# A change to a kernel

A Trainium2 kernel in raw Bass. Each change is traced through the code before it is run; then its result is given, and at the end why.

## The inputs

From the reference program:

~~~python
D_MODEL = 2048
BATCH = 1
SEQ = 256
DEPTH = 1
MIX_WIDTH = D_MODEL
RWKV_WIDTH = MIX_WIDTH // 2
RWKV_HEAD_DIM = 64
RWKV_HEADS = RWKV_WIDTH // RWKV_HEAD_DIM
DECAY_LORA = max(32, int(round(1.8 * RWKV_WIDTH ** 0.5 / 32)) * 32)
AAA_LORA = max(32, int(round(1.8 * RWKV_WIDTH ** 0.5 / 32)) * 32)
GATE_LORA = max(32, int(round(0.6 * RWKV_WIDTH ** 0.8 / 32)) * 32)
RWKV_COLS = 3 * RWKV_WIDTH + DECAY_LORA + AAA_LORA + GATE_LORA
DIFF_WIDTH = MIX_WIDTH - RWKV_WIDTH
DIFF_HEAD_DIM = 64
DIFF_V_DIM = 2 * DIFF_HEAD_DIM
DIFF_HEADS = DIFF_WIDTH // DIFF_V_DIM
DIFF_COLS = 3 * DIFF_WIDTH
IN_COLS = RWKV_COLS + DIFF_COLS
D_FF = 4 * D_MODEL
ROPE_THETA = 10000.0
Q_BLOCK = 128
LN_EPS = 1e-5
RWKV_GN_EPS = 64e-5
SUBLN_EPS = 1e-5
DEEPNORM_ALPHA = (2 * DEPTH) ** 0.25
DEEPNORM_BETA = (8 * DEPTH) ** -0.25
kernel_name = "hymba_rwkv7_diffattn_deepnorm"
~~~

The reference program's inputs, by name, type and shape:

~~~text
x: float32 [1, 256, 2048]
positions: int32 [1, 256]
w_in: float32 [1, 2048, 6432]
mu_shift: float32 [1, 3360]
rwkv_w0: float32 [1, 1024]
rwkv_w_up: float32 [1, 64, 1024]
rwkv_a0: float32 [1, 1024]
rwkv_a_up: float32 [1, 64, 1024]
rwkv_g_up: float32 [1, 160, 1024]
rwkv_k_k: float32 [1, 1024]
rwkv_k_a: float32 [1, 1024]
rwkv_r_k: float32 [1, 16, 64]
rwkv_gn_gain: float32 [1, 1024]
rwkv_gn_bias: float32 [1, 1024]
diff_lambda_q1: float32 [1, 64]
diff_lambda_k1: float32 [1, 64]
diff_lambda_q2: float32 [1, 64]
diff_lambda_k2: float32 [1, 64]
diff_subln_gain: float32 [1, 128]
w_out: float32 [1, 2048, 2048]
ln1_gain: float32 [1, 2048]
ln1_bias: float32 [1, 2048]
w_ff1: float32 [1, 2048, 8192]
w_ff2: float32 [1, 8192, 2048]
ln2_gain: float32 [1, 2048]
ln2_bias: float32 [1, 2048]
~~~

## The kernel

This version passes the check below. Parts that the changes do not touch are left out, as marked.

~~~python
import math
from contextlib import ExitStack
import numpy as np
import concourse.bass as bass
from concourse import mybir
ALU = mybir.AluOpType
ACT = mybir.ActivationFunctionType
F32 = mybir.dt.float32
F32R = mybir.dt.float32r
I32 = mybir.dt.int32
AX_X = mybir.AxisListType.X
P = 128
D = 2048
S = 256
TT_ = S // P
DFF = 4 * D
RW = D // 2
HD = 64
NB = RW // P
DH = 8
KT = D // P
C = 64
NC = S // C
LORA_W, LORA_A, LORA_G = 64, 64, 160
RCOLS = 3 * RW + LORA_W + LORA_A + LORA_G
ALPHA = 2.0 ** 0.25
LAMBDA_INIT = 0.8 - 0.6 * math.exp(-0.3 * 0)
LN_EPS, GN_EPS, SUB_EPS = 1e-5, 64e-5, 1e-5
DECAY = math.exp(-0.5)
NEG = -1e30
UNITS = 32
SLAB = 2048
G_LORA, N_LORA = 0, 3
G_KRV = G_LORA + N_LORA
N_KRV = 12
G_QK = G_KRV + 2 * N_KRV
N_QK = 8
G_VD = G_QK + 2 * N_QK
G_OUT = G_VD + 8
G_FF1 = G_OUT + KT
N_FF1 = DFF // 256
G_FF2 = G_FF1 + 2 * N_FF1
G_END = G_FF2 + DFF // P
NST, NHL = 4, 2
V_MU, V_KK, V_KA, V_RK, V_A0, V_GG, V_GB, V_SG, V_INVF, V_SIGN, V_GNEPS, V_SUBEPS, V_LNEPS = (
    0, 27, 35, 43, 51, 59, 67, 75, 76, 77, 78, 79, 80)
V_IN = 81
V_OMMU, V_OMKA, V_G08 = 81, 108, 116
V_ALL = 120
C_SU, C_IU, C_SL, C_ID, C_BD, C_ONE = 0, 128, 256, 384, 512, 640
C_SMALL = 768
C_LEV, C_M1T = 768, 768 + 6 * 128
C_ATT = C_M1T + 128
C_ALL = C_ATT + 384
# ... lines 55 to 74 left out
def build(nc, t):
    ctx = ExitStack()
    with ctx:
        BASE, SL_BYTES = 16512, 8192
        SMALL = BASE + 25 * SL_BYTES
        def at(name, slot, shape, dtype=F32, byte=0):
            return nc.alloc_sbuf_tensor_at(name, shape, dtype, offset=BASE + slot * SL_BYTES + byte)
        def small(name, col, shape, dtype=F32):
            return nc.alloc_sbuf_tensor_at(name, shape, dtype, offset=SMALL + 4 * col)
        def sem(name):
            return ctx.enter_context(nc.semaphore(name))
# ... lines 86 to 88 left out
        acthi = at("acthi", 8, [P, KT, S], F32R)
        actlo = at("actlo", 10, [P, KT, S], F32R)
        wup = at("wup", 12, [65, RW])
        aup = at("aup", 12, [P, RW], byte=4096)
        sig = at("sig", 13, [P, TT_, RW])
        kr = at("kr", 14, [P, NB, TT_, 2, P])
        e2 = at("e2", 16, [P, NB, S])
        bt = at("bt", 17, [P, NB, S])
        krv = at("krv", 18, [P, 3 * NB, S])
        ki = at("ki", 21, [P, NB, S])
        qk = at("qk", 22, [P, 2 * DH, S])
        xstage = at("xstage", 22, [P, KT, S])
        vd = at("vd", 24, [P, TT_, RW])
        cosb = at("cosb", 24, [P, S])
        sinb = at("sinb", 24, [P, S], byte=1024)
        angt = [at(f"angt{i}", 24, [P, S], byte=2048 + 1024 * i) for i in range(3)]
        posi = at("posi", 24, [P, S], I32, byte=5120)
        rot = [at(f"rot{i}", 12, [P, 2, S], byte=2048 * i) for i in range(2)]
        sqt = at("sqt", 13, [P, 2, S])
        inv = at("inv", 13, [P, 2, S], byte=2048)
        rkt_ = at("rkt_", 13, [P, 2, S], byte=4096)
# ... lines 110 to 120 left out
        AT = at("AT", 8, [P, 16, P])
        TM = at("TM", 9, [P, 16, P])
        XM = at("XM", 10, [P, 16, P])
# ... lines 124 to 143 left out
        cst = small("cst", 0, [P, C_SMALL])
        vec = small("vec", 768, [P, V_ALL])
# ... lines 146 to 159 left out
        ps = ctx.enter_context(nc.psum_tensor("ps", [P, 8, 512], F32))
        s_stage = [sem(f"stage_loaded{i}") for i in range(NST)]
        s_hi, s_lo, s_used = sem("hi_ready"), sem("lo_ready"), sem("slab_used")
        s_free, s_mix = sem("acc_free"), sem("mix_scaled")
        s_x = [sem(f"x_loaded{i}") for i in range(4)]
        s_xhi, s_xlo = sem("act_hi_ready"), sem("act_lo_ready")
        s_cst, s_pos, s_attc, s_levc, s_gup = (
            sem("consts_loaded"), sem("positions_loaded"), sem("attention_consts_loaded"),
            sem("level_masks_loaded"), sem("gate_up_loaded"))
        s_ln1c, s_ln2c, s_xres, s_out = (
            sem("ln1_vectors_loaded"), sem("ln2_vectors_loaded"), sem("x_reloaded"), sem("output_stored"))
        s_vec, s_lup = sem("vectors_ready"), sem("lora_weights_loaded")
        s_lora, s_z, s_sig = sem("lora_activated"), sem("decay_logits"), sem("decay_sigmoid")
        s_item, s_itemd, s_gam = sem("rate_or_cumsum"), sem("rate_or_cumsum_done"), sem("chunk_decay_kept")
        s_ang, s_sin, s_tab = sem("angle_step"), sem("sines_ready"), sem("rotary_tables_ready")
        s_rotc, s_rotm, s_rotd = sem("rot_copied"), sem("rot_multiplied"), sem("rotary_done")
        s_sq, s_ss, s_nrm = sem("kk_squares"), sem("kk_sums"), sem("kk_norms")
        s_ew = sem("elementwise_step")
        s_rk, s_bon, s_kk, s_pl = sem("bonus_terms"), sem("bonus_sums"), sem("kk_ready"), sem("pool_step")
        s_vdc = sem("v_copied")
        s_lamd = sem("lambda_step")
        s_lame = sem("lambda_exps")
        s_sc, s_smd, s_exp, s_at, s_atc, s_o, s_oc = (
# ... lines 183 to 205 left out
        def col(v, n=0):
            return vec[:, v + n:v + n + 1]
        def vcol(v, blk):
            return vec[:, bass.ds(blk + v, 1)]
        def over(ap, n):
            return ap.unsqueeze(1).broadcast_to([ap.shape[0], n, ap.shape[1]])
        def f(ap):
            return ap.bitcast(F32)
        SU, IU, ID = cst[:, C_SU:C_SU + P], cst[:, C_IU:C_IU + P], cst[:, C_ID:C_ID + P]
        BD, ONE = cst[:, C_BD:C_BD + P], cst[:, C_ONE:C_ONE + P]
        M1, M1T = levc[:, 0, :], levc[:, 6, :]
        def banks(a, n=2, lo=0, hi=512):
            return ps[:, a:a + n, lo:hi]
        def units(g):
            return [(hp * 4 + b2 * 2 + a, hp, 2 * g + b2, a) for hp in range(2) for b2 in range(2) for a in range(TT_)]
        def quad(s):
            return [(4 * s + j, P * j, s % 2, 2 * (s // 2) + j // 2, j % 2) for j in range(4)]
        def TTm(u):
            return TTh[u // 16][:, u % 16, :]
        def unit(b, hp, a):
            return (b // 2) * 8 + hp * 4 + (b % 2) * 2 + a
        STEPS = [(half, lev, s) for half in range(2) for lev in range(6) for s in range(4)]
        PER_HEAD = len(STEPS) // DH
        def setups(n):
            return sum(lev == 0 for _, lev, _ in STEPS[:n + 1])
        def updates(n):
            return n + 1 - setups(n)
        def hr(hp):
            return slice(HD * hp, HD * hp + HD)
        def tok(a):
            return slice(P * a, P * a + P)
        @block.sync
        def _(sp):
            sp.dma_start(cst[:, :], t["consts"][:, 0:C_SMALL]).then_inc(s_cst, 16)
            sp.dma_start(vec[:, 0:V_IN], t["vecs"]).then_inc(s_cst, 16)
            for j in range(4):
                sp.dma_start(xstage[:, 4 * j:4 * j + 4, :], t["xT"][:, 4 * j:4 * j + 4, :]).then_inc(s_x[j], 16)
            def slab(n, k, src):
                if not (isinstance(n, int) and n < NST):
                    sp.wait_ge(s_lo, n - (NST - 1))
                sp.dma_start(stage[k % NST][:, :], src).then_inc(s_stage[k % NST], 16)
            def slabs(base, first, last, src):
                with sp.Fori(first, last) as i:
                    for k in range(4):
                        slab(i * 4 + (base + k), base + k, src[bass.ds(i * 4 + k, 1), :, :])
            for g in range(4):
                slab(g, g, t["w_in"][g])
                if g == 1:
                    sp.dma_start(wup[:, :], t["w_up"]).then_inc(s_lup, 16)
                    sp.dma_start(aup[64:128, :], t["a_up"]).then_inc(s_lup, 16)
                    sp.dma_start(posi[:, :], t["positions"].partition_broadcast(P)).then_inc(s_pos, 16)
            slabs(4, 0, (G_OUT - 4) // 4, t["w_in"][4:, :, :])
            for g in range(G_OUT // 4 * 4, G_OUT):
                slab(g, g, t["w_in"][g])
            sp.wait_ge(s_lo, G_OUT)
            sp.dma_start(amask[:, :], t["consts"][:, C_ATT:C_ATT + 3 * P]).then_inc(s_attc, 16)
            for j in range(4):
                sp.dma_start(lamv[:, j, :], t["lam"][j:j + 1, :].partition_broadcast(P)).then_inc(s_attc, 16)
            sp.dma_start(levc[:, :, :], t["consts"][:, C_LEV:C_LEV + 7 * P].rearrange("p (l q) -> p l q", l=7)
                         ).then_inc(s_levc, 16)
            sp.wait_ge(s_sp, 2 * (NC - 1))
            sp.dma_start(gup[:, :, :], t["g_up"]).then_inc(s_gup, 16)
            sp.wait_ge(s_y, 4)
            for g in range(G_OUT, G_OUT + 4):
                slab(g, g, t["w_out"][g - G_OUT])
            sp.dma_start(xres[:, :, :], t["x"].rearrange("(a p) d -> p a d", p=P)).then_inc(s_xres, 16)
            sp.dma_start(gain1[:, :], t["ln1_gain"].partition_broadcast(P)).then_inc(s_ln1c, 16)
            sp.dma_start(bias1[:, :], t["ln1_bias"].partition_broadcast(P)).then_inc(s_ln1c, 16)
            slabs(G_OUT + 4, 0, KT // 4 - 1, t["w_out"][4:, :, :])
            slabs(G_FF1, 0, N_FF1 // 2, t["w_ff1"])
            sp.dma_start(gain2[:, :], t["ln2_gain"].partition_broadcast(P)).then_inc(s_ln2c, 16)
            sp.dma_start(bias2[:, :], t["ln2_bias"].partition_broadcast(P)).then_inc(s_ln2c, 16)
            slabs(G_FF2, 0, DFF // P // 4, t["w_ff2"])
            for a in range(TT_):
                sp.wait_ge(s_lnd, TT_ + a + 1)
                sp.dma_start(t["out"][a * P:(a + 1) * P, :], xres[:, a, :]).then_inc(s_out, 16)
            sp.wait_ge(s_out, 16 * TT_)
        @block.tensor
        def _(pe):
            def mm(out, lhsT, rhs, start=True, stop=True):
                return pe.matmul(out, lhsT, rhs, start=start, stop=stop, skip_group_check=True)
            def halves_ready(g):
                pe.wait_ge(s_hi, g + 1)
                pe.wait_ge(s_lo, g + 1)
            def chunk(b0, g, k0, width=256, slabs=2):
                kts = SLAB // width
                for s in range(slabs):
                    w = (k0 + s) % NHL
                    halves_ready(g + s)
                    for j in range(kts):
                        k = s * kts + j
                        for fb in range(width // P):
                            acc = ps[:, b0 + fb, 0:S]
                            cols = slice(j * width + fb * P, j * width + fb * P + P)
                            mm(acc, whi[w][:, cols], acthi[:, k, :], start=(k == 0), stop=False)
                            mm(acc, whi[w][:, cols], actlo[:, k, :], start=False, stop=False)
                            last = mm(acc, wlo[w][:, cols], acthi[:, k, :], start=False, stop=(k == KT - 1))
                    last.then_inc(s_used, 1)
            def rows(g, k0, n, first, last_):
                w, h = k0 % NHL, n % 2
                halves_ready(g)
                for a in range(TT_):
                    for q in range(4):
# ... lines 309 to 311 left out
                        mm(acc, slo[h][:, tok(a)], whi[w][:, cols], start=False, stop=False)
                        last = mm(acc, shi[h][:, tok(a)], wlo[w][:, cols], start=False, stop=last_)
                last.then_inc(s_used, 1)
            pe.wait_ge(s_xlo, 4)
            chunk(0, 0, 0)
            chunk(2, 2, 2, width=128, slabs=1)
            pe.wait_ge(s_cst, 32)
            pe.wait_ge(s_lup, 32)
            pe.wait_ge(s_lora, 1)
            pe.wait_ge(s_vec, 1)
            for a in range(TT_):
                for q in range(2):
                    mm(ps[:, 4 + 2 * a + q, :], wt[:, tok(a)], wup[:, 512 * q:512 * q + 512]).then_inc(s_z, 1)
            for n in range(2 * NB):
                b, bk = n % NB, 4 + n % 4
# ... lines 327 to 330 left out
                if n < NB:
                    mm(ps[:, bk, 0:S], aup[64:128, P * b:P * b + P], wa[64:128, :]).then_inc(s_item, 1)
                else:
                    for a in range(TT_):
                        last = mm(ps[:, bk, 256 * a:256 * a + 256], sig[:, a, P * b:P * b + P],
                                  cst[:, C_SU:C_SU + 2 * P])
                    last.then_inc(s_item, 1)
            with pe.Fori(0, N_KRV // 2) as i:
                for k in range(2):
                    pe.wait_ge(s_free, i * 2 + (k + 1))
                    chunk(2 * k, i * 4 + (G_KRV + 2 * k), G_KRV + 2 * k)
            with pe.Fori(0, N_QK // 2) as i:
                for k in range(2):
                    pe.wait_ge(s_free, i * 2 + (N_KRV + k + 1))
                    chunk(2 * k, i * 4 + (G_QK + 2 * k), G_QK + 2 * k)
                    pe.wait_ge(s_sq, i * 2 + (k + 1))
                    mm(ps[:, 4 + k, 0:S], BD, sqt[:, k, :]).then_inc(s_ss, 1)
                    pe.wait_ge(s_rk, i * 2 + (k + 1))
                    mm(ps[:, 6 + k, 0:S], BD, rkt_[:, k, :]).then_inc(s_bon, 1)
            for m in range(2):
                pe.wait_ge(s_free, 2 + N_KRV + N_QK - 1 + m)
                for s in range(4):
                    g = G_VD + 4 * m + s
                    halves_ready(g)
# ... lines 355 to 386 left out
            def level_x(n):
                half, lev, s = STEPS[n]
                bk = 2 * (n % 3)
                if n >= 3:
                    if STEPS[n - 3][1]:
                        pe.wait_ge(s_upd, updates(n - 3))
                    else:
                        pe.wait_ge(s_xm, n - 2)
                if lev == 0:
                    for u, o, hp, b, a in quad(4 * half + s):
                        mm(ps[:, bk, o:o + P], kr[hr(hp), b, a, 0, :], bt[hr(hp), b, tok(a)])
                        last = mm(ps[:, bk + 1, o:o + P], bt[hr(hp), b, tok(a)], kr[hr(hp), b, a, 0, :])
                else:
                    if lev == 1:
                        pe.wait_ge(s_init, setups(n - 4))
                    for u, o, hp, b, a in quad(4 * half + s):
                        last = mm(ps[:, bk, o:o + P], AT[:, u % 16, :], TM[:, u % 16, :])
                last.then_inc(s_px, 1)
            def level_t(n):
# ... lines 406 to 414 left out
                last.then_inc(s_ptx, 1)
            pe.wait_ge(s_rotd, N_QK)
            pe.wait_ge(s_vdc, 4)
            pe.wait_ge(s_pl, 4 * NB)
            level_x(0)
            for n in range(len(STEPS)):
                if n + 1 < len(STEPS):
# ... lines 422 to 512 left out
            def mean(g):
                pe.wait_ge(s_yc, g + 1)
                mm(ps[:, g, :], BD, yf[:, 2 * g:2 * g + 2, :]).then_inc(s_mean, 1)
            def var(g):
                pe.wait_ge(s_gsq, g + 1)
                mm(ps[:, g, :], BD, gsq[:, 2 * g:2 * g + 2, :]).then_inc(s_var, 1)
# ... lines 519 to 574 left out
            NF = DFF // P
# ... lines 576 to 589 left out
        def _(act):
            def A(out, in_, func, **kw):
                return act.activation(out, in_, func, **kw)
            def hi(g, k0):
                act.wait_ge(s_stage[k0 % NST], (g - k0) * 4 + 16 * (k0 // NST + 1))
                if not (isinstance(g, int) and g < 2):
                    act.wait_ge(s_used, g - 1)
                A(whi[k0 % NHL][:, :], stage[k0 % NST][:, :], ACT.Copy).then_inc(s_hi, 1)
            def split(src, g, n, h):
                act.wait_ge(s_used, g - 1)
                A(shi[h][:, :], src, ACT.Copy).then_inc(s_ahi, 1)
            for j in range(4):
                act.wait_ge(s_x[j], 16)
                A(acthi[:, 4 * j:4 * j + 4, :], xstage[:, 4 * j:4 * j + 4, :], ACT.Copy).then_inc(s_xhi, 1)
                if j == 1:
                    hi(0, 0)
            hi(1, 1)
            hi(2, 2)
            act.wait_ge(s_vec, 1)
            act.wait_ge(s_used, 2)
            A(wa[:, :], ps[:, 0, 0:S], ACT.Copy, scale=col(V_OMMU, 24))
            A(sg[0][:, :], ps[:, 1, 0:S], ACT.Copy, scale=col(V_OMMU, 25)).then_inc(s_mix, 1)
            hi(3, 3)
            act.wait_ge(s_free, 1)
            A(wt[0:64, :], wa[0:64, :], ACT.Tanh).then_inc(s_lora, 1)
            act.wait_ge(s_used, 3)
# ... lines 616 to 622 left out
            for n in range(2 * NB):
                b, bk = n % NB, 4 + n % 4
                act.wait_ge(s_item, n + 1)
                if n < NB:
                    A(bt[:, b, :], ps[:, bk, 0:S], ACT.Sigmoid, bias=col(V_A0, b)).then_inc(s_itemd, 1)
                else:
                    A(kr[:, b, :, :, :].rearrange("p a e q -> p (a e q)"), ps[:, bk, :], ACT.Exp, scale=-DECAY)
                    A(e2[:, b, :].rearrange("p (a q) -> p a q", a=TT_),
                      ps[:, bk, :].rearrange("p (a e q) -> p a e q", a=TT_, e=2)[:, :, 1, :],
                      ACT.Exp, scale=DECAY).then_inc(s_itemd, 1)
            act.wait_ge(s_ang, 9)
            A(sinb[:, :], angt[0][:, :], ACT.Sin).then_inc(s_sin, 1)
            A(cosb[:, :], angt[2][:, :], ACT.Sin).then_inc(s_sin, 1)
            with act.Fori(0, N_KRV // 2) as i:
                for k in range(2):
                    k0 = G_KRV + 2 * k
                    hi(i * 4 + (k0 + 1), k0 + 1)
                    hi(i * 4 + (k0 + 2), k0 + 2)
                    act.wait_ge(s_used, i * 4 + (k0 + 2))
                    for fb in range(2):
                        blk = i * 4 + (2 * k + fb)
                        last = A(krv[:, bass.ds(blk, 1), :].squeeze(1), ps[:, 2 * k + fb, 0:S], ACT.Copy,
                                 scale=vcol(V_OMMU, blk))
                    last.then_inc(s_mix, 1)
            with act.Fori(0, N_QK // 2) as i:
                for k in range(2):
                    k0 = G_QK + 2 * k
                    b = i * 2 + k
                    hi(i * 4 + (k0 + 1), k0 + 1)
                    act.wait_ge(s_free, 2 + N_KRV)
                    A(sqt[:, k, :], krv[:, bass.ds(b, 1), :].squeeze(1), ACT.Square, scale=vcol(V_KK, b)
                      ).then_inc(s_sq, 1)
                    hi(i * 4 + (k0 + 2), k0 + 2)
                    act.wait_ge(s_used, i * 4 + (k0 + 2))
                    for j in range(4):
                        o, s = 32 * j, 32 * (j ^ 1)
                        last = A(rot[k][o:o + 32, :, :], ps[s:s + 32, 2 * k:2 * k + 2, 0:S], ACT.Copy)
                    last.then_inc(s_rotc, 1)
                    act.wait_ge(s_ss, b + 1)
                    A(inv[:, k, :], ps[:, 4 + k, 0:S], ACT.Sqrt).then_inc(s_nrm, 1)
            for m in range(2):
                g = G_VD + 4 * m
                for s in range(1, 5):
                    if g + s < G_OUT:
                        hi(g + s, g + s)
                act.wait_ge(s_used, g + 4)
                act.wait_ge(s_rotd, N_QK)
                for a in range(TT_):
                    A(vd[:, a, 512 * m:512 * m + 512], ps[:, 2 * m + a, :], ACT.Copy).then_inc(s_vdc, 1)
# ... lines 672 to 761 left out
            NF = DFF // P
# ... lines 763 to 773 left out
        def _(dve):
            TTn, TS, STT = dve.tensor_tensor, dve.tensor_scalar, dve.scalar_tensor_tensor
            def lo(g, k0):
                dve.wait_ge(s_hi, g + 1)
                if not (isinstance(g, int) and g < 2):
                    dve.wait_ge(s_used, g - 1)
                TTn(wlo[k0 % NHL][:, :], stage[k0 % NST][:, :], f(whi[k0 % NHL][:, :]), ALU.subtract
                    ).then_inc(s_lo, 1)
            def mix(out, acc, mu):
                return STT(out[:, 1:S], acc[:, 0:S - 1], mu, out[:, 1:S], ALU.mult, ALU.add)
            dve.wait_ge(s_cst, 32)
            dve.memset(wt[64:65, :], 1.0)
            TS(vec[:, V_OMMU:V_OMMU + 27], vec[:, V_MU:V_MU + 27], -1.0, 1.0, ALU.mult, ALU.add)
            TS(vec[:, V_OMKA:V_OMKA + 8], vec[:, V_KA:V_KA + 8], -1.0, 1.0, ALU.mult, ALU.add)
            TS(vec[:, V_G08:V_G08 + 1], vec[:, V_SG:V_SG + 1], 1.0 - LAMBDA_INIT, None, ALU.mult).then_inc(s_vec, 1)
            for j in range(4):
                dve.wait_ge(s_xhi, j + 1)
                TTn(actlo[:, 4 * j:4 * j + 4, :], xstage[:, 4 * j:4 * j + 4, :], f(acthi[:, 4 * j:4 * j + 4, :]),
                    ALU.subtract).then_inc(s_xlo, 1)
            for g in range(3):
                lo(g, g)
            dve.wait_ge(s_mix, 1)
            mix(wa, ps[:, 0, :], col(V_MU, 24))
            mix(sg[0], ps[:, 1, :], col(V_MU, 25)).then_inc(s_free, 1)
            lo(3, 3)
            dve.wait_ge(s_mix, 2)
            mix(sg[1], ps[:, 2, :], col(V_MU, 26)).then_inc(s_free, 1)
            dve.wait_ge(s_pos, 16)
            MAGIC = 1.5 * 2 ** 23
            n = 0
# ... lines 804 to 815 left out
            dve.wait_ge(s_ang, 8)
            STT(angt[2][:, :], angt[0][:, :], -1.0, angt[0][:, :], ALU.mult, ALU.max).then_inc(s_tab, 1)
            dve.wait_ge(s_tab, 1)
            TS(angt[2][:, :], angt[2][:, :], -1.0, math.pi / 2, ALU.mult, ALU.add).then_inc(s_ang, 1)
            dve.wait_ge(s_sin, 1)
            TS(sinb[:, :], sinb[:, :], col(V_SIGN), None, ALU.mult).then_inc(s_tab, 1)
            dve.wait_ge(s_itemd, 16)
            dve.tensor_copy(gam[:, :, :].rearrange("p b c -> p (b c)").rearrange("p (m c) -> p m c", c=2),
                            kr[:, :, :, 1, C - 1::C].rearrange("p b a c -> p (b a) c")).then_inc(s_gam, 1)
            with dve.Fori(0, N_KRV // 2) as i:
                for k in range(2):
                    k0 = G_KRV + 2 * k
                    lo(i * 4 + (k0 + 1), k0 + 1)
                    lo(i * 4 + (k0 + 2), k0 + 2)
                    dve.wait_ge(s_mix, i * 2 + (k + 3))
                    for fb in range(2):
                        blk = i * 4 + (2 * k + fb)
                        out = krv[:, bass.ds(blk, 1), 1:S].squeeze(1)
                        last = STT(out, ps[:, 2 * k + fb, 0:S - 1], vcol(V_MU, blk), out, ALU.mult, ALU.add)
                    last.then_inc(s_free, 1)
            dve.wait_ge(s_tab, 2)
            dve.wait_ge(s_sin, 2)
            dve.wait_ge(s_gam, 1)
            dve.wait_ge(s_free, 2 + N_KRV)
            with dve.Fori(0, N_QK // 2) as i:
                for k in range(2):
                    k0 = G_QK + 2 * k
                    b = i * 2 + k
                    def at_b(x, o=0):
                        return x[:, bass.ds(b + o, 1), :].squeeze(1)
                    K, R, V = at_b(krv), at_b(krv, NB), at_b(krv, 2 * NB)
                    lo(i * 4 + (k0 + 1), k0 + 1)
                    E = i * 10 + 5 * k
                    TS(at_b(ki), at_b(bt), vcol(V_KA, b), vcol(V_OMKA, b), ALU.mult, ALU.add).then_inc(s_ew, 1)
                    dve.wait_ge(s_ew, E + 1)
                    TTn(at_b(ki), K, at_b(ki), ALU.mult).then_inc(s_ew, 1)
                    dve.wait_ge(s_ew, E + 2)
                    STT(rkt_[:, k, :], R, vcol(V_RK, b), at_b(ki), ALU.mult, ALU.mult).then_inc(s_rk, 1)
                    rt = kr[:, bass.ds(b, 1), :, 1, :].squeeze(1)
                    TTn(rt, rt, R.rearrange("p (a q) -> p a q", a=TT_), ALU.mult).then_inc(s_ew, 1)
                    lo(i * 4 + (k0 + 2), k0 + 2)
                    dve.wait_ge(s_rotc, b + 1)
                    TTn(rot[k][:, :, :], rot[k][:, :, :], over(sinb[:, :], 2), ALU.mult).then_inc(s_rotm, 1)
                    out = qk[:, bass.ds(b * 2, 2), :]
                    TTn(out, ps[:, 2 * k:2 * k + 2, 0:S], over(cosb[:, :], 2), ALU.mult).then_inc(s_free, 1)
                    dve.wait_ge(s_rotm, b + 1)
                    dve.wait_ge(s_free, b + (2 + N_KRV + 1))
                    TTn(out, out, rot[k][:, :, :], ALU.add).then_inc(s_rotd, 1)
                    dve.wait_ge(s_nrm, b + 1)
                    TS(inv[:, k, :], inv[:, k, :], 1e-12, None, ALU.max).then_inc(s_ew, 1)
                    dve.wait_ge(s_ew, E + 4)
                    dve.reciprocal(inv[:, k, :], inv[:, k, :]).then_inc(s_ew, 1)
                    dve.wait_ge(s_ew, E + 5)
                    STT(K, K, vcol(V_KK, b), inv[:, k, :], ALU.mult, ALU.mult).then_inc(s_kk, 1)
                    dve.wait_ge(s_bon, b + 1)
                    TTn(R, V, ps[:, 6 + k, 0:S], ALU.mult).then_inc(s_kk, 1)
            for g in range(G_VD + 1, G_OUT):
                lo(g, g)
            dve.wait_ge(s_attc, 80)
            for j in range(2):
                dve.tensor_tensor_reduce(lamt[:, j, :], lamv[:, 2 * j, :], lamv[:, 2 * j + 1, :], 1.0, 0.0,
                                         ALU.mult, ALU.add, lam[:, j:j + 1]).then_inc(s_lamd, 1)
            dve.wait_ge(s_lame, 1)
            TTn(lam[:, 2:3], lam[:, 1:2], lam[:, 0:1], ALU.subtract).then_inc(s_lamd, 1)
            dve.wait_ge(s_lamd, 3)
            TS(lam[:, 3:4], lam[:, 2:3], LAMBDA_INIT, None, ALU.subtract).then_inc(s_lamd, 1)
# ... lines 882 to 920 left out
            def level_x(n):
                half, lev, s = STEPS[n]
                bk, u, uh = 2 * (n % 3), slice(4 * s, 4 * s + 4), TTh[half]
                ab = ps[:, bk, :].rearrange("p (u q) -> p u q", q=P)
                bb = ps[:, bk + 1, :].rearrange("p (u q) -> p u q", q=P)
                dve.wait_ge(s_px, n + 1)
                if lev == 0:
                    STT(TM[:, u, :], ab, -1.0, over(M1, 4), ALU.mult, ALU.mult)
                    STT(uh[:, u, :], bb, -1.0, over(M1T, 4), ALU.mult, ALU.mult)
                    TTn(AT[:, u, :], bb, over(SU, 4), ALU.mult).then_inc(s_xm, 1)
                else:
                    TTn(XM[:, u, :], ab, over(levc[:, lev, :], 4), ALU.mult).then_inc(s_xm, 1)
# ... lines 933 to 1018 left out
            def split(src, n, h, used):
                dve.wait_ge(s_ahi, n + 1)
                if used is not None:
                    dve.wait_ge(s_used, used)
                TTn(slo[h][:, :], src, f(shi[h][:, :]), ALU.subtract).then_inc(s_alo, 1)
# ... lines 1024 to 1074 left out
            NF = DFF // P
# ... lines 1076 to 1081 left out
            for k in range(NF - 4, NF - 1):
                lo(G_FF2 + k + 1, G_FF2 + k + 1)
                split(hid[:, k + 1, :], KT + k + 1, (k + 1) % 2, G_FF2 + k)
            dve.wait_ge(s_used, G_END)
            dve.wait_ge(s_ln2c, 32)
            layer_norm(1, gain2, bias2)
        @block.gpsimd
        def _(pool):
            PT = pool.tensor_tensor
            with pool.Fori(0, NB) as b:
                def at_b(x):
                    return x[:, bass.ds(b, 1), :].squeeze(1)
                kk, bb, kb_, e = at_b(krv), at_b(bt), at_b(ki), at_b(e2)
                kt = kr[:, bass.ds(b, 1), :, 0, :].squeeze(1)
                pool.wait_ge(s_kk, b * 2 + 1)
                PT(kt, kt, kk.rearrange("p (a q) -> p a q", a=TT_), ALU.mult).then_inc(s_pl, 1)
                PT(bb, bb, kk, ALU.mult).then_inc(s_pl, 1)
                pool.wait_ge(s_pl, b * 4 + 2)
                PT(bb, bb, e, ALU.mult).then_inc(s_pl, 1)
                PT(kb_, kb_, e, ALU.mult).then_inc(s_pl, 1)
            for q in range(8):
                u = slice(4 * (q % 4), 4 * (q % 4) + 4)
                n = STEPS.index((q // 4, 0, q % 4))
                pool.wait_ge(s_xm, n + 1)
                PT(TM[:, u, :], TM[:, u, :], over(ID, 4), ALU.add)
                tt = TTh[q // 4][:, u, :]
                PT(tt, tt, over(ID, 4), ALU.add).then_inc(s_init, 1)
            for c in range(3):
                if c == 0:
                    pool.wait_ge(s_tr, 4)
                if c == 2:
                    pool.wait_ge(s_upd, updates(len(STEPS) - 1))
                PT(gm[c][:, :, :], over(BD, NB), gam[:, :, c:c + 1].broadcast_to([P, NB, P]), ALU.mult
                   ).then_inc(s_gm, 1)
OUT_SHAPE = (1, S, D)
def layout(inputs):
    a = {k: np.asarray(v) for k, v in inputs.items()}
    w_in = a["w_in"][0]
    def cut(w, c0, width, slabs):
        piece = w[:, c0:c0 + width].reshape(slabs, KT // slabs, P, width)
        return piece.transpose(0, 2, 1, 3).reshape(slabs, P, -1)
    slabs = [cut(w_in, 3 * RW, 256, 2), cut(w_in, RCOLS - P, P, 1)]
    for base in (RW, 0, 2 * RW):
        slabs += [cut(w_in, base + 256 * j, 256, 2) for j in range(RW // 256)]
    slabs += [cut(w_in, RCOLS + 256 * j, 256, 2) for j in range(2 * RW // 256)]
    slabs += [cut(w_in, RCOLS + 2 * RW + 512 * j, 512, 4) for j in range(2)]
    ff1 = np.concatenate([cut(a["w_ff1"][0], 256 * j, 256, 2) for j in range(N_FF1)])
    def blocks(v):
        return np.asarray(v).reshape(-1, P).T
    mu = a["mu_shift"][0]
    inv_freq = np.float32(10000.0) ** (-np.arange(0, HD, 2, dtype=np.float32) / np.float32(HD))
    vecs = np.concatenate([
# ... lines 1134 to 1138 left out
        np.tile(inv_freq, 4).reshape(P, 1).astype(np.float32),
        np.tile(np.repeat(np.array([-1.0, 1.0], np.float32), 32), 2).reshape(P, 1),
        np.full((P, 1), GN_EPS, np.float32), np.full((P, 1), SUB_EPS, np.float32),
        np.full((P, 1), LN_EPS, np.float32)], axis=1)
# ... lines 1143 to 1157 left out
def kernel(**inputs):
# ... lines 1159 to 1162 left out
    t = {n: nc.dram_tensor(n, a.shape, mybir.dt.from_np(a.dtype), kind="ExternalInput").ap()
         for n, a in arrays.items()}
    t["out"] = nc.dram_tensor("out", (S, D), F32, kind="ExternalOutput").ap()
# ... lines 1166 to 1169 left out
~~~

## The check

Each version is built for the chip and then run in the instruction-level simulator with its race detector on. The run must end, and the outputs must be finite and agree with the reference within bounds. A version can fail by a data race, a semaphore race, a deadlock, NaN or inf, wrong values, a read of memory that it has not written, or a refusal by the build. The simulator fills memory that was never written with NaN and refuses most reads of bytes that still belong to an earlier tile. The race detector takes semaphore waits and drains, with what follows from them, as order. Queue order serves between TensorE's matmuls and transposes, except in the row-tile case below; on another engine it does not order a compute instruction's write after an earlier compute instruction's read, whatever the distance. It also counts as data races, when nothing orders them, two engines on one PSUM bank and 32-partition quadrant, reads included; two matmuls from different row tiles of one tiling mode into one bank and quadrant; and two Pool instructions in which different Q7 cores both read or both write the same 16 partitions, the cores being counted from each operand's start partition. A wait on an engine's compute instruction covers its earlier compute instructions. Most reads of SBUF or PSUM bytes last written under another tensor's name are refused, padding included.

## Change 1, to the kernel above

~~~diff
--- before.py
+++ after.py
@@ -31,11 +31,11 @@
 UNITS = 32
 SLAB = 2048
 G_LORA, N_LORA = 0, 3
-G_KRV = G_LORA + N_LORA
-N_KRV = 12
-G_QK = G_KRV + 2 * N_KRV
+G_MIX = G_LORA + N_LORA
 N_QK = 8
-G_VD = G_QK + 2 * N_QK
+N_MIX = 3 * RW // 256 + N_QK
+PER = 5
+G_VD = G_MIX + 2 * N_MIX
 G_OUT = G_VD + 8
 G_FF1 = G_OUT + KT
 N_FF1 = DFF // 256
@@ -103,7 +103,7 @@
         sinb = at("sinb", 24, [P, S], byte=1024)
         angt = [at(f"angt{i}", 24, [P, S], byte=2048 + 1024 * i) for i in range(3)]
         posi = at("posi", 24, [P, S], I32, byte=5120)
-        rot = [at(f"rot{i}", 12, [P, 2, S], byte=2048 * i) for i in range(2)]
+        rot = at("rot", 12, [P, 2, S])
         sqt = at("sqt", 13, [P, 2, S])
         inv = at("inv", 13, [P, 2, S], byte=2048)
         rkt_ = at("rkt_", 13, [P, 2, S], byte=4096)
@@ -168,6 +168,7 @@
             sem("level_masks_loaded"), sem("gate_up_loaded"))
         s_ln1c, s_ln2c, s_xres, s_out = (
             sem("ln1_vectors_loaded"), sem("ln2_vectors_loaded"), sem("x_reloaded"), sem("output_stored"))
+        s_vecl = sem("vectors_loaded")
         s_vec, s_lup = sem("vectors_ready"), sem("lora_weights_loaded")
         s_lora, s_z, s_sig = sem("lora_activated"), sem("decay_logits"), sem("decay_sigmoid")
         s_item, s_itemd, s_gam = sem("rate_or_cumsum"), sem("rate_or_cumsum_done"), sem("chunk_decay_kept")
@@ -176,6 +177,7 @@
         s_sq, s_ss, s_nrm = sem("kk_squares"), sem("kk_sums"), sem("kk_norms")
         s_ew = sem("elementwise_step")
         s_rk, s_bon, s_kk, s_pl = sem("bonus_terms"), sem("bonus_sums"), sem("kk_ready"), sem("pool_step")
+        s_bonv = sem("bonus_ready")
         s_vdc = sem("v_copied")
         s_lamd = sem("lambda_step")
         s_lame = sem("lambda_exps")
@@ -236,10 +238,6 @@
             return slice(P * a, P * a + P)
         @block.sync
         def _(sp):
-            sp.dma_start(cst[:, :], t["consts"][:, 0:C_SMALL]).then_inc(s_cst, 16)
-            sp.dma_start(vec[:, 0:V_IN], t["vecs"]).then_inc(s_cst, 16)
-            for j in range(4):
-                sp.dma_start(xstage[:, 4 * j:4 * j + 4, :], t["xT"][:, 4 * j:4 * j + 4, :]).then_inc(s_x[j], 16)
             def slab(n, k, src):
                 if not (isinstance(n, int) and n < NST):
                     sp.wait_ge(s_lo, n - (NST - 1))
@@ -248,12 +246,20 @@
                 with sp.Fori(first, last) as i:
                     for k in range(4):
                         slab(i * 4 + (base + k), base + k, src[bass.ds(i * 4 + k, 1), :, :])
-            for g in range(4):
-                slab(g, g, t["w_in"][g])
-                if g == 1:
-                    sp.dma_start(wup[:, :], t["w_up"]).then_inc(s_lup, 16)
-                    sp.dma_start(aup[64:128, :], t["a_up"]).then_inc(s_lup, 16)
-                    sp.dma_start(posi[:, :], t["positions"].partition_broadcast(P)).then_inc(s_pos, 16)
+            def x_piece(j):
+                sp.dma_start(xstage[:, 4 * j:4 * j + 4, :], t["xT"][:, 4 * j:4 * j + 4, :]).then_inc(s_x[j], 16)
+            x_piece(0)
+            slab(0, 0, t["w_in"][0])
+            for j in range(1, 4):
+                x_piece(j)
+            slab(1, 1, t["w_in"][1])
+            sp.dma_start(vec[:, 0:V_IN], t["vecs"]).then_inc(s_vecl, 16)
+            slab(2, 2, t["w_in"][2])
+            sp.dma_start(wup[:, :], t["w_up"]).then_inc(s_lup, 16)
+            sp.dma_start(aup[64:128, :], t["a_up"]).then_inc(s_lup, 16)
+            sp.dma_start(cst[:, :], t["consts"][:, 0:C_SMALL]).then_inc(s_cst, 16)
+            slab(3, 3, t["w_in"][3])
+            sp.dma_start(posi[:, :], t["positions"].partition_broadcast(P)).then_inc(s_pos, 16)
             slabs(4, 0, (G_OUT - 4) // 4, t["w_in"][4:, :, :])
             for g in range(G_OUT // 4 * 4, G_OUT):
                 slab(g, g, t["w_in"][g])
@@ -287,13 +293,15 @@
             def halves_ready(g):
                 pe.wait_ge(s_hi, g + 1)
                 pe.wait_ge(s_lo, g + 1)
-            def chunk(b0, g, k0, width=256, slabs=2):
+            def chunk(b0, g, k0, width=256, slabs=2, first=False):
                 kts = SLAB // width
                 for s in range(slabs):
                     w = (k0 + s) % NHL
                     halves_ready(g + s)
                     for j in range(kts):
                         k = s * kts + j
+                        if first and k % 4 == 0:
+                            pe.wait_ge(s_xlo, k // 4 + 1)
                         for fb in range(width // P):
                             acc = ps[:, b0 + fb, 0:S]
                             cols = slice(j * width + fb * P, j * width + fb * P + P)
@@ -312,10 +320,9 @@
                         mm(acc, slo[h][:, tok(a)], whi[w][:, cols], start=False, stop=False)
                         last = mm(acc, shi[h][:, tok(a)], wlo[w][:, cols], start=False, stop=last_)
                 last.then_inc(s_used, 1)
-            pe.wait_ge(s_xlo, 4)
-            chunk(0, 0, 0)
+            chunk(0, 0, 0, first=True)
             chunk(2, 2, 2, width=128, slabs=1)
-            pe.wait_ge(s_cst, 32)
+            pe.wait_ge(s_cst, 16)
             pe.wait_ge(s_lup, 32)
             pe.wait_ge(s_lora, 1)
             pe.wait_ge(s_vec, 1)
@@ -335,20 +342,20 @@
                         last = mm(ps[:, bk, 256 * a:256 * a + 256], sig[:, a, P * b:P * b + P],
                                   cst[:, C_SU:C_SU + 2 * P])
                     last.then_inc(s_item, 1)
-            with pe.Fori(0, N_KRV // 2) as i:
-                for k in range(2):
-                    pe.wait_ge(s_free, i * 2 + (k + 1))
-                    chunk(2 * k, i * 4 + (G_KRV + 2 * k), G_KRV + 2 * k)
-            with pe.Fori(0, N_QK // 2) as i:
-                for k in range(2):
-                    pe.wait_ge(s_free, i * 2 + (N_KRV + k + 1))
-                    chunk(2 * k, i * 4 + (G_QK + 2 * k), G_QK + 2 * k)
-                    pe.wait_ge(s_sq, i * 2 + (k + 1))
-                    mm(ps[:, 4 + k, 0:S], BD, sqt[:, k, :]).then_inc(s_ss, 1)
-                    pe.wait_ge(s_rk, i * 2 + (k + 1))
-                    mm(ps[:, 6 + k, 0:S], BD, rkt_[:, k, :]).then_inc(s_bon, 1)
+            with pe.Fori(0, NB // 4) as i:
+                for jj in range(2):
+                    for c in range(PER):
+                        m, k0 = PER * jj + c, G_MIX + 2 * (PER * jj + c)
+                        pe.wait_ge(s_free, i * (2 * PER) + (m + 1))
+                        chunk(2 * (m % 2), i * (4 * PER) + k0, k0)
+                        if c == 1:
+                            pe.wait_ge(s_sq, i * 2 + (jj + 1))
+                            mm(ps[:, 4 + jj, :], BD, sqt[:, :, :]).then_inc(s_ss, 1)
+                        if c == 2:
+                            pe.wait_ge(s_rk, i * 2 + (jj + 1))
+                            mm(ps[:, 6 + jj, :], BD, rkt_[:, :, :]).then_inc(s_bon, 1)
             for m in range(2):
-                pe.wait_ge(s_free, 2 + N_KRV + N_QK - 1 + m)
+                pe.wait_ge(s_free, 2 + N_MIX - 1 + m)
                 for s in range(4):
                     g = G_VD + 4 * m + s
                     halves_ready(g)
@@ -415,7 +422,7 @@
                 last.then_inc(s_ptx, 1)
             pe.wait_ge(s_rotd, N_QK)
             pe.wait_ge(s_vdc, 4)
-            pe.wait_ge(s_pl, 4 * NB)
+            pe.wait_ge(s_pl, 4 * NB // 2)
             level_x(0)
             for n in range(len(STEPS)):
                 if n + 1 < len(STEPS):
@@ -598,11 +605,13 @@
             def split(src, g, n, h):
                 act.wait_ge(s_used, g - 1)
                 A(shi[h][:, :], src, ACT.Copy).then_inc(s_ahi, 1)
-            for j in range(4):
+            def x_hi(j):
                 act.wait_ge(s_x[j], 16)
                 A(acthi[:, 4 * j:4 * j + 4, :], xstage[:, 4 * j:4 * j + 4, :], ACT.Copy).then_inc(s_xhi, 1)
-                if j == 1:
-                    hi(0, 0)
+            x_hi(0)
+            hi(0, 0)
+            for j in range(1, 4):
+                x_hi(j)
             hi(1, 1)
             hi(2, 2)
             act.wait_ge(s_vec, 1)
@@ -633,33 +642,38 @@
             act.wait_ge(s_ang, 9)
             A(sinb[:, :], angt[0][:, :], ACT.Sin).then_inc(s_sin, 1)
             A(cosb[:, :], angt[2][:, :], ACT.Sin).then_inc(s_sin, 1)
-            with act.Fori(0, N_KRV // 2) as i:
-                for k in range(2):
-                    k0 = G_KRV + 2 * k
-                    hi(i * 4 + (k0 + 1), k0 + 1)
-                    hi(i * 4 + (k0 + 2), k0 + 2)
-                    act.wait_ge(s_used, i * 4 + (k0 + 2))
-                    for fb in range(2):
-                        blk = i * 4 + (2 * k + fb)
-                        last = A(krv[:, bass.ds(blk, 1), :].squeeze(1), ps[:, 2 * k + fb, 0:S], ACT.Copy,
-                                 scale=vcol(V_OMMU, blk))
-                    last.then_inc(s_mix, 1)
-            with act.Fori(0, N_QK // 2) as i:
-                for k in range(2):
-                    k0 = G_QK + 2 * k
-                    b = i * 2 + k
-                    hi(i * 4 + (k0 + 1), k0 + 1)
-                    act.wait_ge(s_free, 2 + N_KRV)
-                    A(sqt[:, k, :], krv[:, bass.ds(b, 1), :].squeeze(1), ACT.Square, scale=vcol(V_KK, b)
-                      ).then_inc(s_sq, 1)
-                    hi(i * 4 + (k0 + 2), k0 + 2)
-                    act.wait_ge(s_used, i * 4 + (k0 + 2))
-                    for j in range(4):
-                        o, s = 32 * j, 32 * (j ^ 1)
-                        last = A(rot[k][o:o + 32, :, :], ps[s:s + 32, 2 * k:2 * k + 2, 0:S], ACT.Copy)
-                    last.then_inc(s_rotc, 1)
-                    act.wait_ge(s_ss, b + 1)
-                    A(inv[:, k, :], ps[:, 4 + k, 0:S], ACT.Sqrt).then_inc(s_nrm, 1)
+            with act.Fori(0, NB // 4) as i:
+                for jj in range(2):
+                    for c in range(PER):
+                        m, k0 = PER * jj + c, G_MIX + 2 * (PER * jj + c)
+                        p0 = 2 * (m % 2)
+                        hi(i * (4 * PER) + (k0 + 1), k0 + 1)
+                        if c == 1:
+                            act.wait_ge(s_free, i * (2 * PER) + (PER * jj + 3))
+                            for fb in range(2):
+                                b = i * 4 + (2 * jj + fb)
+                                last = A(sqt[:, fb, :], krv[:, bass.ds(b, 1), :].squeeze(1), ACT.Square,
+                                         scale=vcol(V_KK, b))
+                            last.then_inc(s_sq, 1)
+                        if c == 2:
+                            act.wait_ge(s_ss, i * 2 + (jj + 1))
+                            A(inv[:, :, :].rearrange("p b q -> p (b q)"), ps[:, 4 + jj, :], ACT.Sqrt).then_inc(s_nrm, 1)
+                        hi(i * (4 * PER) + (k0 + 2), k0 + 2)
+                        act.wait_ge(s_used, i * (4 * PER) + (k0 + 2))
+                        if c < 3:
+                            for fb in range(2):
+                                blk = i * 4 + (NB * c + 2 * jj + fb)
+                                last = A(krv[:, bass.ds(blk, 1), :].squeeze(1), ps[:, p0 + fb, 0:S], ACT.Copy,
+                                         scale=vcol(V_OMMU, blk))
+                            last.then_inc(s_mix, 1)
+                        else:
+                            n = 2 * jj + c - 3
+                            if n:
+                                act.wait_ge(s_rotd, i * 4 + n)
+                            for j in range(4):
+                                o, s = 32 * j, 32 * (j ^ 1)
+                                last = A(rot[o:o + 32, :, :], ps[s:s + 32, p0:p0 + 2, 0:S], ACT.Copy)
+                            last.then_inc(s_rotc, 1)
             for m in range(2):
                 g = G_VD + 4 * m
                 for s in range(1, 5):
@@ -781,17 +795,21 @@
                     ).then_inc(s_lo, 1)
             def mix(out, acc, mu):
                 return STT(out[:, 1:S], acc[:, 0:S - 1], mu, out[:, 1:S], ALU.mult, ALU.add)
-            dve.wait_ge(s_cst, 32)
+            def x_lo(j):
+                dve.wait_ge(s_xhi, j + 1)
+                TTn(actlo[:, 4 * j:4 * j + 4, :], xstage[:, 4 * j:4 * j + 4, :], f(acthi[:, 4 * j:4 * j + 4, :]),
+                    ALU.subtract).then_inc(s_xlo, 1)
             dve.memset(wt[64:65, :], 1.0)
+            x_lo(0)
+            lo(0, 0)
+            for j in range(1, 4):
+                x_lo(j)
+            lo(1, 1)
+            dve.wait_ge(s_vecl, 16)
             TS(vec[:, V_OMMU:V_OMMU + 27], vec[:, V_MU:V_MU + 27], -1.0, 1.0, ALU.mult, ALU.add)
             TS(vec[:, V_OMKA:V_OMKA + 8], vec[:, V_KA:V_KA + 8], -1.0, 1.0, ALU.mult, ALU.add)
             TS(vec[:, V_G08:V_G08 + 1], vec[:, V_SG:V_SG + 1], 1.0 - LAMBDA_INIT, None, ALU.mult).then_inc(s_vec, 1)
-            for j in range(4):
-                dve.wait_ge(s_xhi, j + 1)
-                TTn(actlo[:, 4 * j:4 * j + 4, :], xstage[:, 4 * j:4 * j + 4, :], f(acthi[:, 4 * j:4 * j + 4, :]),
-                    ALU.subtract).then_inc(s_xlo, 1)
-            for g in range(3):
-                lo(g, g)
+            lo(2, 2)
             dve.wait_ge(s_mix, 1)
             mix(wa, ps[:, 0, :], col(V_MU, 24))
             mix(sg[0], ps[:, 1, :], col(V_MU, 25)).then_inc(s_free, 1)
@@ -822,53 +840,69 @@
             dve.wait_ge(s_itemd, 16)
             dve.tensor_copy(gam[:, :, :].rearrange("p b c -> p (b c)").rearrange("p (m c) -> p m c", c=2),
                             kr[:, :, :, 1, C - 1::C].rearrange("p b a c -> p (b a) c")).then_inc(s_gam, 1)
-            with dve.Fori(0, N_KRV // 2) as i:
-                for k in range(2):
-                    k0 = G_KRV + 2 * k
-                    lo(i * 4 + (k0 + 1), k0 + 1)
-                    lo(i * 4 + (k0 + 2), k0 + 2)
-                    dve.wait_ge(s_mix, i * 2 + (k + 3))
-                    for fb in range(2):
-                        blk = i * 4 + (2 * k + fb)
-                        out = krv[:, bass.ds(blk, 1), 1:S].squeeze(1)
-                        last = STT(out, ps[:, 2 * k + fb, 0:S - 1], vcol(V_MU, blk), out, ALU.mult, ALU.add)
-                    last.then_inc(s_free, 1)
             dve.wait_ge(s_tab, 2)
             dve.wait_ge(s_sin, 2)
             dve.wait_ge(s_gam, 1)
-            dve.wait_ge(s_free, 2 + N_KRV)
-            with dve.Fori(0, N_QK // 2) as i:
-                for k in range(2):
-                    k0 = G_QK + 2 * k
-                    b = i * 2 + k
-                    def at_b(x, o=0):
-                        return x[:, bass.ds(b + o, 1), :].squeeze(1)
-                    K, R, V = at_b(krv), at_b(krv, NB), at_b(krv, 2 * NB)
-                    lo(i * 4 + (k0 + 1), k0 + 1)
-                    E = i * 10 + 5 * k
-                    TS(at_b(ki), at_b(bt), vcol(V_KA, b), vcol(V_OMKA, b), ALU.mult, ALU.add).then_inc(s_ew, 1)
-                    dve.wait_ge(s_ew, E + 1)
-                    TTn(at_b(ki), K, at_b(ki), ALU.mult).then_inc(s_ew, 1)
-                    dve.wait_ge(s_ew, E + 2)
-                    STT(rkt_[:, k, :], R, vcol(V_RK, b), at_b(ki), ALU.mult, ALU.mult).then_inc(s_rk, 1)
-                    rt = kr[:, bass.ds(b, 1), :, 1, :].squeeze(1)
-                    TTn(rt, rt, R.rearrange("p (a q) -> p a q", a=TT_), ALU.mult).then_inc(s_ew, 1)
-                    lo(i * 4 + (k0 + 2), k0 + 2)
-                    dve.wait_ge(s_rotc, b + 1)
-                    TTn(rot[k][:, :, :], rot[k][:, :, :], over(sinb[:, :], 2), ALU.mult).then_inc(s_rotm, 1)
-                    out = qk[:, bass.ds(b * 2, 2), :]
-                    TTn(out, ps[:, 2 * k:2 * k + 2, 0:S], over(cosb[:, :], 2), ALU.mult).then_inc(s_free, 1)
-                    dve.wait_ge(s_rotm, b + 1)
-                    dve.wait_ge(s_free, b + (2 + N_KRV + 1))
-                    TTn(out, out, rot[k][:, :, :], ALU.add).then_inc(s_rotd, 1)
-                    dve.wait_ge(s_nrm, b + 1)
-                    TS(inv[:, k, :], inv[:, k, :], 1e-12, None, ALU.max).then_inc(s_ew, 1)
-                    dve.wait_ge(s_ew, E + 4)
-                    dve.reciprocal(inv[:, k, :], inv[:, k, :]).then_inc(s_ew, 1)
-                    dve.wait_ge(s_ew, E + 5)
-                    STT(K, K, vcol(V_KK, b), inv[:, k, :], ALU.mult, ALU.mult).then_inc(s_kk, 1)
-                    dve.wait_ge(s_bon, b + 1)
-                    TTn(R, V, ps[:, 6 + k, 0:S], ALU.mult).then_inc(s_kk, 1)
+            with dve.Fori(0, NB // 4) as i:
+                for jj in range(2):
+                    def pair(x, o=0):
+                        return x[:, bass.ds(i * 4 + (2 * jj + o), 2), :]
+                    def one(x, fb, o=0):
+                        return x[:, bass.ds(i * 4 + (2 * jj + fb + o), 1), :].squeeze(1)
+                    K, R, V, E = pair(krv), pair(krv, NB), pair(krv, 2 * NB), i * 8 + 4 * jj
+                    for c in range(PER):
+                        m, k0 = PER * jj + c, G_MIX + 2 * (PER * jj + c)
+                        p0 = 2 * (m % 2)
+                        lo(i * (4 * PER) + (k0 + 1), k0 + 1)
+                        if c == 1:
+                            for fb in range(2):
+                                b = i * 4 + (2 * jj + fb)
+                                last = TS(one(ki, fb), one(bt, fb), vcol(V_KA, b), vcol(V_OMKA, b), ALU.mult, ALU.add)
+                            last.then_inc(s_ew, 1)
+                            dve.wait_ge(s_ew, E + 1)
+                            dve.wait_ge(s_free, i * (2 * PER) + (PER * jj + 3))
+                            TTn(pair(ki), K, pair(ki), ALU.mult).then_inc(s_ew, 1)
+                        if c == 2:
+                            dve.wait_ge(s_ew, E + 2)
+                            dve.wait_ge(s_free, i * (2 * PER) + (PER * jj + 4))
+                            for fb in range(2):
+                                last = STT(rkt_[:, fb, :], one(krv, fb, NB), vcol(V_RK, i * 4 + (2 * jj + fb)),
+                                           one(ki, fb), ALU.mult, ALU.mult)
+                            last.then_inc(s_rk, 1)
+                            rt = kr[:, bass.ds(i * 4 + 2 * jj, 2), :, 1, :]
+                            TTn(rt, rt, R.rearrange("p b (a q) -> p b a q", a=TT_), ALU.mult)
+                        if c == 3:
+                            for fb in range(2):
+                                last = STT(one(krv, fb), one(krv, fb), vcol(V_KK, i * 4 + (2 * jj + fb)),
+                                           inv[:, fb, :], ALU.mult, ALU.mult)
+                            last.then_inc(s_kk, 1)
+                        if c == 4:
+                            dve.wait_ge(s_bon, i * 2 + (jj + 1))
+                            dve.wait_ge(s_free, i * (2 * PER) + (PER * jj + 5))
+                            TTn(R, V, ps[:, 6 + jj, :].rearrange("p (b q) -> p b q", b=2), ALU.mult).then_inc(s_bonv, 1)
+                        lo(i * (4 * PER) + (k0 + 2), k0 + 2)
+                        if c < 3:
+                            dve.wait_ge(s_mix, i * 6 + (3 * jj + c + 3))
+                            for fb in range(2):
+                                blk = i * 4 + (NB * c + 2 * jj + fb)
+                                out = krv[:, bass.ds(blk, 1), 1:S].squeeze(1)
+                                last = STT(out, ps[:, p0 + fb, 0:S - 1], vcol(V_MU, blk), out, ALU.mult, ALU.add)
+                            last.then_inc(s_free, 1)
+                        else:
+                            n = 2 * jj + c - 3
+                            dve.wait_ge(s_rotc, i * 4 + (n + 1))
+                            out = qk[:, bass.ds(i * 8 + 2 * n, 2), :]
+                            TTn(out, ps[:, p0:p0 + 2, 0:S], over(cosb[:, :], 2), ALU.mult).then_inc(s_free, 1)
+                            TTn(rot[:, :, :], rot[:, :, :], over(sinb[:, :], 2), ALU.mult).then_inc(s_rotm, 1)
+                            dve.wait_ge(s_rotm, i * 4 + (n + 1))
+                            dve.wait_ge(s_free, i * (2 * PER) + (m + 3))
+                            TTn(out, out, rot[:, :, :], ALU.add).then_inc(s_rotd, 1)
+                        if c == 2:
+                            dve.wait_ge(s_nrm, i * 2 + (jj + 1))
+                            TS(inv[:, :, :], inv[:, :, :], 1e-12, None, ALU.max).then_inc(s_ew, 1)
+                            dve.wait_ge(s_ew, E + 3)
+                            dve.reciprocal(inv[:, :, :], inv[:, :, :]).then_inc(s_ew, 1)
+                            dve.wait_ge(s_ew, E + 4)
             for g in range(G_VD + 1, G_OUT):
                 lo(g, g)
             dve.wait_ge(s_attc, 80)
@@ -1088,15 +1122,15 @@
         @block.gpsimd
         def _(pool):
             PT = pool.tensor_tensor
-            with pool.Fori(0, NB) as b:
-                def at_b(x):
-                    return x[:, bass.ds(b, 1), :].squeeze(1)
-                kk, bb, kb_, e = at_b(krv), at_b(bt), at_b(ki), at_b(e2)
-                kt = kr[:, bass.ds(b, 1), :, 0, :].squeeze(1)
-                pool.wait_ge(s_kk, b * 2 + 1)
-                PT(kt, kt, kk.rearrange("p (a q) -> p a q", a=TT_), ALU.mult).then_inc(s_pl, 1)
+            with pool.Fori(0, NB // 2) as j:
+                def pair(x):
+                    return x[:, bass.ds(j * 2, 2), :]
+                kk, bb, kb_, e = pair(krv), pair(bt), pair(ki), pair(e2)
+                kt = kr[:, bass.ds(j * 2, 2), :, 0, :]
+                pool.wait_ge(s_kk, j + 1)
                 PT(bb, bb, kk, ALU.mult).then_inc(s_pl, 1)
-                pool.wait_ge(s_pl, b * 4 + 2)
+                PT(kt, kt, kk.rearrange("p b (a q) -> p b a q", a=TT_), ALU.mult).then_inc(s_pl, 1)
+                pool.wait_ge(s_pl, j * 4 + 2)
                 PT(bb, bb, e, ALU.mult).then_inc(s_pl, 1)
                 PT(kb_, kb_, e, ALU.mult).then_inc(s_pl, 1)
             for q in range(8):
@@ -1121,9 +1155,9 @@
         piece = w[:, c0:c0 + width].reshape(slabs, KT // slabs, P, width)
         return piece.transpose(0, 2, 1, 3).reshape(slabs, P, -1)
     slabs = [cut(w_in, 3 * RW, 256, 2), cut(w_in, RCOLS - P, P, 1)]
-    for base in (RW, 0, 2 * RW):
-        slabs += [cut(w_in, base + 256 * j, 256, 2) for j in range(RW // 256)]
-    slabs += [cut(w_in, RCOLS + 256 * j, 256, 2) for j in range(2 * RW // 256)]
+    for j in range(RW // 256):
+        slabs += [cut(w_in, base + 256 * j, 256, 2) for base in (RW, 0, 2 * RW)]
+        slabs += [cut(w_in, RCOLS + 256 * n, 256, 2) for n in (2 * j, 2 * j + 1)]
     slabs += [cut(w_in, RCOLS + 2 * RW + 512 * j, 512, 4) for j in range(2)]
     ff1 = np.concatenate([cut(a["w_ff1"][0], 256 * j, 256, 2) for j in range(N_FF1)])
     def blocks(v):
~~~

### Trace

1. Hunks in order.
 - Constants: G_MIX=3, N_MIX=12+8=20, PER=5, G_VD=43, which equals the old 3+24+16.
 - `rot` becomes one 2 KiB buffer in slot 12. Semaphores `s_vecl` and `s_bonv` are new.
 - Sync: the opening DMAs are reordered, and `s_cst` now counts only `cst`.
 - PE: `chunk(first=True)` waits per x piece; `s_cst` 16; one loop of 2 trips × 2 × 5 chunks; 512-column sums into banks 4+jj and 6+jj; `s_pl` 16.
 - ACT: `x_hi`, and a merged loop over `krv`, `sqt`, `inv`, `rot`.
 - DVE: `x_lo`, later vector work, and a merged loop over `ki`, `rkt_`, `kr`, `krv`, `qk`.
 - Pool: works on pairs. Host: weight slabs interleaved.

2. Can the opening deadlock? The first four slabs carry no wait.
 - ACT runs x_hi(0), hi(0), x_hi(1..3), hi(1), hi(2). DVE runs x_lo(0), lo(0), x_lo(1..3), lo(1), then `s_vecl`, `s_vec`, lo(2).
 - PE needs `s_xlo` 1 and 2 in slab 0, and 3 and 4 in slab 1.
 - hi(2) and lo(2) need `s_used` 1, which comes after slab 0. `act.wait_ge(s_vec, 1)` follows hi(2), while DVE's `s_vec` needs, after lo(1), only the vector load. No circle forms.

3. Does the removed DVE wait for 32 leave a read bare? `vec` is covered by `s_vecl` 16. PE waits `s_cst` 16 before the item matmuls. DVE waits `s_itemd` 16, behind those matmuls, before the printed `SU` use. Pool reads `ID` after `s_xm`. An `s_cst` wait in left-out lines cannot be judged.

4. Slab counts. A trip is 20 slabs, a multiple of 4 and of 2, so the stage and half indices hold.
 - `hi` waits (g-k0)*4 more in trip 1, which is 80 = 16*5, five more loads of that stage.
 - The first hi in the loop is 4. The last is 20+21+2=43=G_VD, and the next section starts at 44. DVE's `lo` numbers match.
 - Sync still loads 4..47 and then 48..50.

5. Accumulator banks 0-3. Global chunk q (q = 10i+m) waits `s_free` q+1.
 - Lora gives 2. q=0 needs 1 (banks 0,1) and q=1 needs 2 (bank 2). q=2 needs 3, the release of q=0.
 - q=10 needs 11, the release of q=8. q=19 needs 20, the release of q=17. V needs 21 and 22, the releases of q=18 and q=19.
 - For q/k chunks the release is the cosine multiply, behind `s_rotc`, so ACT's reads are over too. ACT's next reads are in the other bank pair.

6. Mixed-value counts. DVE waits `s_mix` at i*6+3*jj+c+3: the first is 3 (lora gave 2), i=0,jj=1,c=0 is 6, and the last is 6+3+2+3=14=2+12. K, R and V become ready at `s_free` 5jj+3, 5jj+4 and 5jj+5 plus 10i, exactly the waits at c=1, 2 and 4.

7. Could the waits inside one group form a circle?
 - At c=1 ACT has issued hi(k0+1) before it waits for K, and K's release comes from DVE's c=0.
 - PE finishes chunk 1, whose two slabs need no later item, then waits `s_sq`. ACT issues Square before hi(k0+2).
 - ACT at c=2 waits `s_ss`, which PE issues before chunk 2. PE after chunk 2 waits `s_rk`, which DVE gives before lo(k0+2). DVE waits `s_nrm` only after releasing V, and Sqrt precedes ACT's hi(k0+2).
 - At c=4 DVE waits `s_bon`, issued right after chunk 2. The chain always runs backwards.

8. Banks 4-7. The first sum goes to bank 4 behind `s_sq`, which ACT gives after all item reads. Bank 6 is behind `s_rk`, after DVE saw `s_itemd` 16. In trip 1 bank 4 is rewritten behind a Square later than the old Sqrt, and bank 6 behind an `s_rk` later than the old bonus read. Each output is 512 fp32, one bank.

9. Reuse of the single buffers.
 - `sqt`: ACT waited `s_ss` of the last group before the next Square.
 - `rkt_`: DVE waited `s_bon` at c=4.
 - `inv`: DVE reads it at c=3; ACT rewrites it after a c=1 wait on a later `s_free`, and a wait covers DVE's earlier instructions.
 - `rot`: ACT waits `s_rotd` i*4+n only if n is nonzero. Is i=1, n=0 open? The last reader gives `s_rotd` 4 in q=9. ACT at i=1,c=1 waits `s_free` 13, which DVE gives at q=10, after that add. It is covered.

10. Same-engine order on DVE, where the Trainium skill says the drain does not make read-after-write safe.
 - `s_ew` has four increments a group: the TS pair 1, `ki` product 2, `max` 3, reciprocal 4. E=i*8+4jj; each is waited before its reader.
 - K is overwritten at c=3: the `ki` product was waited as E+2, and ACT's Square precedes Sqrt and `s_nrm`.
 - R is overwritten at c=4. The `rkt_` read is behind `s_bon`. The `kr` product carries no increment but precedes `max`, waited as E+3.
 - The cosine product precedes the sine product, and both `s_rotm` and `s_free` i*10+m+3 are waited before the add.
 - `s_bonv` has no printed waiter. The last bonus product precedes the increment to `s_free` 22, which DVE waits, and `s_rotd` 8.

11. Aliases: `rot` over `wup` and `sqt`/`inv`/`rkt_` over `sig` come after PE's item matmuls, seen through `s_item` or `s_itemd`. `qk` over `xstage` comes after all x pieces, through PE and `s_mix`. `vd` over `cosb` waits `s_rotd` 8 = 4*2.

12. Pool. Trip j waits `s_kk` j+1; each group gives one, four in all. `s_pl` 4j+2 covers the `bb` and `kt` products, and the following products touch `bb` and `ki`. The total is 16 = 4*NB//2. DVE's reads of `bt` and `ki` precede `s_kk`. All operands start at partition 0.

13. Operand forms. `kr[:, ds, :, 0, :]` has three free dimensions, [2,2,128] with steps 512, 256, 1; the outer two even merge. The split view of `krv` has matching shape. `mm(ps[:, 4 + jj, :], BD, sqt[:, :, :])` has the form of the printed `mean` matmul. PSUM supplies one input of the bonus product.

14. Weight order. Group j=2i+jj gives K, R, V at 256j, then q/k pieces 2j and 2j+1. DVE writes `qk` at 8i+2n with n=2jj+c-3, twice the piece number. `krv` blocks 8c+4i+2jj match, and `vecs` keeps its order.

15. Forecast: the changed counts close on first, middle and last trips. The riskiest new access is ACT's rewrite of the single `rot` at i=1, n=0, closed by `act.wait_ge(s_free, i * (2 * PER) + (PER * jj + 3))`. What remains is left-out waits on renumbered semaphores and the builder's handling of larger loop bodies. A pass is expected.

Verdict before the run: it passes the check (chance of passing: 86 in 100).

### Result

The version passed the check.

## Why change 1 passed

A near version failed with a data race:

~~~text
RaceCondition: Single-core race (core 0)
READ(krv_65) without proper synchronization with prior op WRITE(krv_65) which is DVE instruction #37, but this READ is only synchronized with DVE instructions through #35.
[cut]
~~~

From that version to this one:

~~~diff
--- before.py
+++ after.py
@@ -861,7 +861,9 @@
                             last.then_inc(s_ew, 1)
                             dve.wait_ge(s_ew, E + 1)
+                            dve.wait_ge(s_free, i * (2 * PER) + (PER * jj + 3))
                             TTn(pair(ki), K, pair(ki), ALU.mult).then_inc(s_ew, 1)
                         if c == 2:
                             dve.wait_ge(s_ew, E + 2)
+                            dve.wait_ge(s_free, i * (2 * PER) + (PER * jj + 4))
                             for fb in range(2):
                                 last = STT(rkt_[:, fb, :], one(krv, fb, NB), vcol(V_RK, i * 4 + (2 * jj + fb)),
@@ -877,4 +879,5 @@
                         if c == 4:
                             dve.wait_ge(s_bon, i * 2 + (jj + 1))
+                            dve.wait_ge(s_free, i * (2 * PER) + (PER * jj + 5))
                             TTn(R, V, ps[:, 6 + jj, :].rearrange("p (b q) -> p b q", b=2), ALU.mult).then_inc(s_bonv, 1)
                         lo(i * (4 * PER) + (k0 + 2), k0 + 2)
~~~

The easiest break is on DVE itself. In one group, R is written at the end of the c=1 turn, and `rkt_` reads it at c=2. The `dve.wait_ge(s_ew, E + 2)` there names the `ki` product, which stands before that write. Only `dve.wait_ge(s_free, i * (2 * PER) + (PER * jj + 4))` reaches R's second STT; in the first group it asks for 4.

The near version lacks this line. Its message fits: after the `ki` product come `lo(k0+2)` and then R's first STT, two instructions on. That likely makes #35 the product and #37 the STT, with the `rkt_` STT as reader; the message names no reader.

The other two added waits look redundant by the check's rule that a wait covers earlier instructions. K's STTs precede the increment to E+1, and V's precede `max`, waited as E+3. Neither was removed alone (not run).

The deciding rule, that DVE program order does not make a read after a write safe, comes from the message and the Trainium skill's Vector page. The single buffers also hold by counts: the rewrite of `rot` in trip 1 follows a wait for `s_free` 13, given after the add behind `s_rotd` 4.

The trace in hindsight. The forecast was right. Step 6 decided it: it matched K, R and V to `s_free` 5jj+3, 5jj+4 and 5jj+5 plus 10i at c=1, 2 and 4, and the near version lacks exactly those waits. It did not single out R's wait as the needed one, and step 15 ranked `rot` as riskier. Steps 5, 7, 9 and 10 recount correctly.

Step 3 left open a possible `s_cst` wait in left-out lines, and step 15 left open left-out waits and the builder's handling of larger loop bodies. The pass settles these for the simulator and the build, not for a chip.

To carry over. When DVE loops are merged so that a value is produced between two steps of an older chain, check for each read that the semaphore count waited on belongs to an instruction at or after the write, since a count from the older chain can stop just before it.
